# A change to a kernel

A Trainium2 kernel in raw Bass. Each change is traced through the code before it is run; then its result is given, and at the end why.

## The inputs

From the reference program:

~~~python
D_MODEL = 1024
BATCH = 1
SEQ = 256
DEPTH = 1
HEAD_DIM = 64
DA_HEADS = 4
DA_QK = DA_HEADS * 2 * HEAD_DIM
DA_V = DA_HEADS * 2 * HEAD_DIM
NA_HEADS = 8
NA_W = NA_HEADS * HEAD_DIM
GRID_W = 64
NA_ROWS = 8
NA_COLS = 16
Q_BLOCK = 128
D_FF = int(math.ceil(8 * D_MODEL / 3 / 256) * 256)
IN_COLS = 2 * DA_QK + DA_V + 3 * NA_W + 2 * D_MODEL
EPS = 1e-6
NEG = -1e30
MLA_HEADS = 8
MLA_NOPE_DIM = 64
MLA_ROPE_DIM = 32
MLA_QK_DIM = MLA_NOPE_DIM + MLA_ROPE_DIM
MLA_V_DIM = 64
MLA_WIDTH = MLA_HEADS * MLA_V_DIM
MLA_Q_RANK = 384
MLA_KV_RANK = 256
ROPE_THETA = 10000.0
GLA_HEADS = 4
GLA_DV = D_MODEL // 2
GLA_DK = GLA_DV // 2
GLA_HEAD_K = GLA_DK // GLA_HEADS
GLA_HEAD_V = GLA_DV // GLA_HEADS
GLA_GATE_RANK = 16
GLA_GATE_TAU = 16.0
GLA_CHUNK = 64
D_FF_2 = -(-8 * D_MODEL // (3 * 256)) * 256
NORM_EPS = 1e-6
IN_SIZES = (MLA_Q_RANK, MLA_KV_RANK, MLA_ROPE_DIM,
            GLA_DK, GLA_DK, GLA_DV, GLA_GATE_RANK, GLA_DV,
            D_MODEL, D_MODEL)
def setup_inputs(seed=0):
    out = dict(first_inputs(seed))
    for name, value in second_inputs(seed + 1).items():
        if name != "x":
            out[name + "_2"] = value
    return out
def setup_inputs(seed=0):
    import zlib
    import numpy as np
    out = dict(_drawn_inputs(seed))
    spreads = {}
    factors = {'subln_w': 3.056,
     'rpb': 2.714,
     'post_mix_w': 2.982,
     'pre_ffn_w': 3.124,
     'post_ffn_w': 4.538,
     'ln_mix_2': 6.456,
     'mla_norm_cq_2': 8.0,
     'mla_norm_ckv_2': 8.0,
     'gla_b_gate_2': 6.942,
     'gla_norm_2': 8.0,
     'ln_ffn_2': 16.566,
     'final_norm_2': 8.075}
    for name, (base, spread) in spreads.items():
        noise = np.random.default_rng([zlib.crc32(name.encode()), seed]).standard_normal(out[name].shape)
        drawn = base * np.exp(spread * noise) if base else spread * noise
        out[name] = __import__('jax').numpy.asarray(drawn.astype(out[name].dtype))
    for name, factor in factors.items():
        out[name] = (out[name] * factor).astype(out[name].dtype)
    return out
~~~

## The kernel

This version passes the check below. Parts that the changes do not touch are left out, as marked.

~~~python
import math
from contextlib import ExitStack
import concourse.bass as bass
from concourse import mybir
F32 = mybir.dt.float32
F32R = mybir.dt.float32r
BF16 = mybir.dt.bfloat16
I32 = mybir.dt.int32
U32 = mybir.dt.uint32
ALU = mybir.AluOpType
ACT = mybir.ActivationFunctionType
AX = mybir.AxisListType
P = 128
SEQ = 256
TOKS = SEQ // P
D = 1024
KD = D // P
D_FF = 2816
KF = D_FF // P
EPS = 1e-6
FAR = 1e30
BIG = 3e38
DA_HEADS, NA_HEADS, HD = 4, 8, 64
GRID, NA_ROWS, NA_COLS = 64, 8, 16
RPB_ROW, RPB_HEAD = 2 * NA_COLS - 1, (2 * NA_ROWS - 1) * (2 * NA_COLS - 1)
RPB_SPAN = 5 * RPB_ROW + GRID
MLA_H, NOPE, ROPE, MLA_QK, MLA_V = 8, 64, 32, 96, 64
Q_RANK, KV_RANK = 384, 256
GLA_H, GLA_DK, GLA_DV, GLA_CHUNK = 4, 64, 128, 64
LEVELS = (32, 16, 8, 4, 2, 1)
GAIN_COLS = {"pre_mix_w": (0, 8), "pre_ffn_w": (8, 8), "ln_mix_2": (16, 8), "ln_ffn_2": (24, 8),
             "mla_norm_cq_2": (32, 3), "mla_norm_ckv_2": (35, 2), "subln_w": (37, 1), "gla_norm_2": (38, 1)}
N_GAIN = 39
RING = 9
TILED = ("na", "mla")
PIECES = (slice(0, 512), slice(512, 768), slice(768, 1024))
SUPER = [
# ... lines 38 to 63 left out
SC = {s[0]: s for s in SUPER}
# ... lines 65 to 78 left out
PER = {"up5": 2, "up25": 2, "gla_qk": 2}
def banks(name):
    if name in ("up5", "up25"):
        return ((512, 0),)
    return ((384, 0), (304, 384)) if name == "latent" else tuple((p[2], p[3]) for p in SC[name][3])
FIRST, UNITS = {}, []
# ... lines 85 to 87 left out
def unit_of(name, kt):
    return FIRST[name] + kt // PER.get(name, 1)
def last_strip(name, kt):
    return (kt + 1) % PER.get(name, 1) == 0
def width_of(name):
    return sum(p[2] for p in SC[name][3])
def strips(u):
    name, kt = UNITS[u]
    w = width_of(name)
    return [(kt + j, j * w, w) for j in range(PER.get(name, 1))]
def loads(u):
    name, kt = UNITS[u]
    out = []
    for m, c, w, d in sorted(SC[name][3], key=lambda p: p[3]):
        if out and out[-1][0] == m and out[-1][2] + out[-1][3] == c:
            out[-1][3] += w
        else:
            out.append([m, kt, c, w, d])
    return out
def timeline(last=None):
    out = []
    def do(*step):
        return ("do",) + step
# ... lines 111 to 123 left out
    def run(name, sizes, after={}, halves=False):
        first, n = 0, SC[name][2]
        for size in sizes:
            for t in range(TOKS):
                kts = range(first, first + size)
                if halves and t == TOKS - 1 and first + size == n:
                    for b in range(3):
                        out.extend(("mm", name, t, kt, b) for kt in kts)
                        out.append(("take_half", name, t, b))
                    continue
                for kt in kts:
                    out.append(("mm", name, t, kt, None))
                    out.extend(after.get((t, kt), ()))
                if first + size == n:
                    out.append(("take", name, t))
            first += size
    def ffn(up, down, tag, nxt):
        def two_strips(j):
            return [do("ffn_turn", f"{up}{i}", t) for i in (j - 2, j - 1) for t in range(TOKS)]
        run(f"{up}0", [4, 4], {(0, 1): [do("stats", tag, 0)], (0, 2): [do("norm_turn", tag, 1)],
                               (1, 0): [do("stats", tag, 1)]})
        for j in range(1, 6):
            run(f"{up}{j}", [4, 4], {(1, 0): two_strips(j)} if j % 2 == 0 else {})
        after = {(1, 0): two_strips(6)}
        if up == "up":
            after[0, 5] = [do("rope_args")]
            after[0, 7] = [do("rope")]
            after[0, 9] = [do("masks")]
        if nxt:
            after[1, KF - 3] = [do("norm_turn", nxt, 0)]
        run(down, [4, 4, 4, 5, 5], after, halves=nxt is None)
# ... lines 155 to 184 left out
    FIRST_OF = ("share", "q_b_turn", "k_b_turn", "pv", "da_out", "heads_out", "pair", "turn_p", "combine", "score",
# ... lines 186 to 241 left out
def program(nc, known, last, ins, out):
    marks, counts, sems = {}, {}, {}
    steps = timeline(last)
    ctx = ExitStack()
    with ctx:
        def tick(name, key=None, by=1):
            if name not in sems:
                sems[name] = ctx.enter_context(nc.semaphore(name))
            counts[name] = counts.get(name, 0) + by
            marks[name, key] = counts[name]
            return sems[name], by
        def at(name, key=None):
            if name not in sems:
                sems[name] = ctx.enter_context(nc.semaphore(name))
            return sems[name], known.get((name, key), 1) if known else 1
        def last_of(name):
            return sems[name], counts[name]
        def sb(name, shape, dtype=F32, scope=ctx):
            return scope.enter_context(nc.sbuf_tensor(name, shape, dtype))
        hi = sb("weights_high", [P, RING, 1024], F32R)
        with ExitStack() as s:
            raw = sb("weights_raw", [P, RING, 1024], F32, s)
        lo = sb("weights_low", [P, RING, 1024], F32R)
        row = sb("row", [P, TOKS, D])
        hT = [sb("h_high", [P, KD, SEQ], F32R), sb("h_low", [P, KD, SEQ], F32R)]
        yT = [sb("y_high", [P, KD, SEQ], F32R), sb("y_low", [P, KD, SEQ], F32R)]
        gain = sb("gain", [P, D])
        ident = sb("ident", [P, P])
        stats = sb("stats", [P, 256])
        causal = sb("causal", [P, SEQ])
        upto = sb("sum_up_to", [P, P])
        after = sb("sum_after", [P, P])
        lmask = sb("level_mask", [P, 7, GLA_CHUNK])
        gcol = sb("gain_columns", [P, N_GAIN])
        grow = sb("gain_rows", [N_GAIN, P])
        half = sb("minus_half", [P, 4])
        lam = sb("lambda", [P, 4])
# ... lines 279 to 286 left out
        def sb1(name, shape, dtype=F32):
            return sb(name, shape, dtype, att1)
# ... lines 289 to 303 left out
        with ExitStack() as s:
# ... lines 305 to 312 left out
            ED = sb("level_decay", [P, 2, SEQ], F32, s)
            QE = sb("level_decay_2", [P, 2, SEQ], F32, s)
            gz, EDs = QE, (ED, QE, gl)
            AC = sb("gla_attn_parts", [P, 2, 4, GLA_CHUNK], F32, s)
            AT = sb("gla_attn_T", [P, TOKS, 2, 2, 2, GLA_CHUNK], F32, s)
            ST = sb("gla_states", [P, 3, 2, GLA_DV], F32, s)
        with ExitStack() as s:
            gb2 = sb("gates_b2", [P, TOKS, D], F32, s)
            q0T, k0T = (sb(f"{n}_latent_first", [MLA_QK, MLA_H, P], F32, s) for n in "qk")
            q1T = [sb(f"q_latent_{part}", [MLA_QK, MLA_H, P], F32R, s) for part in ("high", "low")]
            kmT = [sb(f"k_latent_{part}", [MLA_QK, MLA_H, SEQ], F32R, s) for part in ("high", "low")]
            PT2 = sb("probs_T_2", [P, 2, 512], F32, s)
        with ExitStack() as s:
            fT = [sb("f_high", [P, KF - KD, SEQ], F32R, s), sb("f_low", [P, KF - KD, SEQ], F32R, s)]
            fe = sb("silu_tmp", [P, 2, TOKS, 512], F32, s)
        with ExitStack() as s:
            sb("three_groups", [P, 11264], F32, s)
            ga2 = sb("gates_a2", [P, TOKS, D], F32, s)
            sil = sb("silu_og_probs_2", [P, TOKS, 512], F32, s)
            T2 = sil
            klr = sb("k_rope_gate_lr", [P, TOKS, ROPE + 16], F32, s)
            kr = klr[:, :, 0:ROPE].rearrange("p t (a d) -> p t a d", a=2)
            lrT = sb("gate_lr_T", [80, P], F32, s)
            ktm = sb("k_latent", [P, TOKS, MLA_H, MLA_QK], F32, s)
            vm = sb("v_latent", [P, TOKS, 512], F32, s)
            rt = sb("rope_tmp", [P, 2, MLA_H, 2, 16], F32, s)
            ob2 = sb("heads_2", [P, TOKS, 512], F32, s)
            gb_w = sb("gla_bias_bc", [P, 256], F32, s)
            wg2 = sb("gla_gate2", [80, 256], F32, s)
        acc = ctx.enter_context(nc.psum_tensor("acc", [P, 4, 512], F32))
        aux = [ctx.enter_context(nc.psum_tensor(f"aux{i}", [P, 512], F32)) for i in range(4)]
        def acc_of(t):
            return acc[:, 2 * t:2 * t + 2, :]
        free_col = [0]
        cols = {}
        def stat(key, n=1):
            if key not in cols:
                cols[key] = free_col[0]
                free_col[0] += n
                assert free_col[0] <= 256
            return stats[:, cols[key]:cols[key] + n]
        def operand(name, kt):
            if name in ("branch_a", "mla_o"):
                return yT, kt
            if name in ("branch_b", "gla_o"):
                return yT, 4 + kt
            if name == "uq":
                return yT, kt
            if name == "ukv":
                return yT, 3 + kt
            if name in ("down", "down2"):
                return (yT, kt) if kt < KD else (fT, kt - KD)
            return hT, kt
        OPERAND_READY = {"qk_a": "mix", "branch_a": "y_da", "branch_b": "y_na", "out": "merged", "up0": "ffn",
                         "latent": "mix2", "uq": "latent", "ukv": "latent", "gla_o": "y_gla", "mla_o": "y_mla",
                         "out2": "merged2", "up20": "ffn2"}
        TURN_READY = {"ffn": ("residual", "out"), "mix2": ("residual", "down"), "ffn2": ("residual", "out2")}
# ... lines 370 to 397 left out
        def ahead_of(i, early=0.0):
            n = used_before[i]
            while n < n_units and due[n] <= when[i] + early:
                n += 1
            return n
        names = [s_[0] for s_ in SUPER if FIRST[s_[0]] < n_units]
        def slot_free(u):
            name, kt = UNITS[u]
            return ("mm_done", (name, TOKS - 1)) if kt + PER.get(name, 1) == SC[name][2] else ("weights_used", u)
        def att_q(kind, hb, i, part=0):
            qt, n = divmod(i, 4)
            s_ = slice(qt * P, qt * P + P)
            if kind == "mla":
                return (q1T[part] if qt else q0T)[:, 2 * n + hb, :]
            return (qaT if kind == "da" else qbT)[part][hb * HD:hb * HD + HD, n, s_]
        def att_k(kind, hb, i, part=0):
            qt, n = divmod(i, 4)
            if kind == "mla":
                return (kmT[part] if qt else k0T)[:, 2 * n + hb, :]
            return (kaT if kind == "da" else kbT)[part][hb * HD:hb * HD + HD, n, :]
        def att_keys(kind, i):
            return (i // 4 + 1) * P if kind == "mla" else SEQ
        def paired(kind, i):
            return kind == "mla" and i < 4
        def first_col(kind, i, hb):
            return 256 * (i % 2) + 128 * hb if paired(kind, i) else 256 * hb
# ... lines 424 to 459 left out
        def scores(kind, i, hb):
            if kind == "mla":
                c = first_col(kind, i, hb)
                return aux[bank_of[kind, i]][:, c:c + att_keys(kind, i)]
            return aux[bank_of[kind, i - i % 2 + hb]][:, i % 2 * 256:i % 2 * 256 + SEQ]
# ... lines 465 to 470 left out
            def load_x(t, c, n):
                sp.dma_start(x[:, t, c:c + n], dram["x"][0, t * P:(t + 1) * P, c:c + n])\
                    .then_inc(*tick(f"x_loaded{t}_{c}", None, 16))
            def bc(ap, n=P):
                return ap.to_broadcast([n, ap.shape[-1]]) if ap.shape[0] == 1 else ap
            def load_small(dst, src, key):
                sp.dma_start(dst, src).then_inc(*tick("small_loaded", key, 16))
# ... lines 478 to 541 left out
        def _(act):
            split = [0]
            def advance(n):
                while split[0] < min(n, n_units):
# ... lines 546 to 557 left out
                    for kt, d, w in strips(u):
                        g = gain_col(UNITS[u][0], kt)
                        if g is not None:
                            act.wait_ge(*at("gains", int(g >= KD)))
                        nc.scalar.activation(hi[:, u % RING, d:d + w], raw[:, u % RING, d:d + w], ACT.Copy,
                                             scale=1.0 if g is None else gcol[:, g:g + 1])\
                            .then_inc(*tick("high_ready", (u, kt)))
                    split[0] += 1
            def turned_high(key, bank, n, dst, kt0, t, scale=1.0):
                act.wait_ge(*at("turned", key))
                nc.scalar.activation(dst[0][:, kt0:kt0 + n, t * P:(t + 1) * P],
                                     aux[bank][:, 0:n * P].rearrange("p (k s) -> p k s", k=n), ACT.Copy,
                                     scale=scale).then_inc(*tick("turned_high", key))
            def sum_squares(src, junk, key):
                nc.scalar.activation(junk, src, ACT.Square, accum_out=stat(("ss", key))).then_inc(
                    *tick("sumsq", key))
            def pre_norm(tag, t):
                sum_squares(x[:, t, :], row[:, t, :], (tag, t))
            def scaled(key, t):
                act.wait_ge(*at("rstd", (key, t)))
                return stat(("rstd", (key, t)))
            def take(name, t):
# ... lines 580 to 585 left out
                elif name in ("v_a_q_b", "k_b_v_b"):
                    act.wait_ge(*at("turned", ("qk_a", t, 1) if name == "v_a_q_b" else ("q_b", t)))
                    nc.scalar.activation(row[:, t, 0:512], a1 if name == "v_a_q_b" else a0, ACT.Copy,
                                         scale=scaled("mix", t)).then_inc(*tick("acc_act", (name, t)))
# ... lines 590 to 596 left out
                    nc.scalar.activation(g.rearrange("p (b c) -> p b c", b=2), acc_of(t), ACT.Tanh,
                                         scale=stat(("half", ("mix2", t)))).then_inc(*tick("acc_act", (name, t)))
                elif name in ("out", "down"):
                    junk = fe[:, 0, t, :].bitcast(BF16)
                    sum_squares(acc_of(t), junk.rearrange("p (b c) -> p b c", b=2), ("post_" + name, t))
                elif name.startswith("up"):
                    w = SC[name][3][0][2]
                    j = int(name[-1])
                    if j > 1:
                        act.wait_ge(*at("turned", (name[:-1] + str(j - 2), t)))
                    tag = "ffn2" if len(name) == 4 else "ffn"
                    act.wait_ge(*at("half", (tag, t)))
                    nc.scalar.activation(fe[:, j % 2, t, 0:w], a0[:, 0:w], ACT.Tanh, scale=stat(("half", (tag, t))))\
                        .then_inc(*tick("act", ("ffn_tanh", name, t)))
                elif name == "latent":
                    act.wait_ge(*at("acc_vec", ("latent", t)))
                    junk = ob2[:, t, :].bitcast(BF16)
                    for key, c in (("cq", slice(0, Q_RANK)), ("ckv", slice(Q_RANK, Q_RANK + KV_RANK))):
                        sum_squares(row[:, t, c], junk[:, c], (key, t))
# ... lines 616 to 622 left out
                elif name == "uq":
                    act.wait_ge(*at("turned", ("latent", t, 1)))
                    act.wait_ge(*at("minus_cq", t))
                    nc.scalar.activation(row[:, t, 0:768].rearrange("p (b c) -> p b c", b=2),
# ... lines 627 to 634 left out
                elif name == "down2":
                    act.wait_ge(*at("residual", (name, t, 1)))
                    sum_squares(x[:, t, :], row[:, TOKS - 1, :], ("final", t))
                    act.wait_ge(*at("vec", ("final_gained", "first")))
                    nc.scalar.activation(row[:, t, :], row[:, t, :], ACT.Copy, scale=scaled("final", t))\
                        .then_inc(*tick("normed_first"))
            def take_half(name, t, b):
                c = PIECES[b]
                if b < 2:
                    act.wait_ge(*at("residual", (name, t, b)))
                    sum_squares(x[:, t, c], fe[:, 0, b, 0:c.stop - c.start], ("final", t, b))
                else:
                    act.wait_ge(*at("vec", ("final_gained", b)))
                    nc.scalar.activation(row[:, t, 640:D], row[:, t, 640:D], ACT.Copy,
                                         scale=scaled("final", t)).then_inc(*tick("normed_right"))
                    act.wait_ge(*at("normed_right"))
                    act.dma_start(out[0, t * P:(t + 1) * P, 640:D], row[:, t, 640:D])\
                        .then_inc(*tick("stored_right", None, 16))
            GAIN = {"ffn": ("down", "post_ffn_w"), "mix2": ("final", "final_norm_2")}
            def step(kind, *a):
# ... lines 655 to 679 left out
                elif kind == "qk_a_turn":
                    t, = a
                    act.wait_ge(*at("turned", ("qk_a", t, 1)))
                    nc.scalar.activation(kaT[0][:, :, t * P:(t + 1) * P],
                                         aux[2 * t + 1][:, :].rearrange("p (k s) -> p k s", k=4), ACT.Copy)\
                        .then_inc(*tick("turned_out", ("k_a", t)))
                elif kind == "q_b_turn":
                    t, = a
                    act.wait_ge(*at("turned", ("q_b", t)))
                    nc.scalar.activation(qbT[0][:, :, t * P:(t + 1) * P],
                                         aux[bank_of["q_b", t]][:, :].rearrange("p (k s) -> p k s", k=4),
                                         ACT.Copy, scale=-HD ** -0.5).then_inc(*tick("turned_out", ("q_b", t)))
                elif kind == "k_b_turn":
                    t, = a
                    act.wait_ge(*at("turned", ("k_b", t)))
                    nc.scalar.activation(kbT[0][:, :, t * P:(t + 1) * P],
                                         aux[bank_of["k_b", t]][:, :].rearrange("p (k s) -> p k s", k=4), ACT.Copy)\
                        .then_inc(*tick("turned_out", ("k_b", t)))
                elif kind == "score":
                    kind, i = a
                    n = att_keys(kind, i)
                    T = probs[kind]
# ... lines 702 to 708 left out
                elif kind == "turn_p" and paired(a[0], a[1]):
                    kind, i = a
                    if i % 2 == 0:
                        marks["turned_out", ("p", kind, i)] = counts["turned_out"] + 1
                        return
                    act.wait_ge(*at("turned", ("p", kind, i)))
                    if i >= 2:
                        act.wait_ge(*at("pv_done", (kind, i - 2)))
# ... lines 717 to 720 left out
                elif kind == "turn_p":
                    kind, i = a
                    act.wait_ge(*at("turned", ("p", kind, i)))
                    if i >= 2:
                        act.wait_ge(*at("pv_done", (kind, i - 2)))
# ... lines 726 to 731 left out
                elif kind == "da_out":
# ... lines 733 to 735 left out
                    nc.scalar.activation(row[:, qt, 512 + n * P:512 + n * P + P], aux[bank_of["da", i]][:, 0:P],
                                         ACT.Copy).then_inc(*tick("act", ("da_out", i)))
                    if i >= 2:
                        act.wait_ge(*at("sumsq", ("da_head", i - 2)))
# ... lines 740 to 745 left out
                elif kind == "heads_out" and a[0] in TILED:
                    kind, i = a
                    qt, n = divmod(i, 4)
                    if paired(kind, i):
# ... lines 750 to 753 left out
                        nc.scalar.activation(yT[0][:, n - 1:n + 1, qt * P:(qt + 1) * P],
                                             aux[bank_of[kind, i]][:, 0:2 * P].rearrange("p (k s) -> p k s", k=2),
                                             ACT.Copy).then_inc(*tick("turned_high", ("heads", kind, i)))
                        return
                    act.wait_ge(*at("pv_done", (kind, i)))
                    nc.scalar.activation(yT[0][:, {"na": 4, "mla": 0}[kind] + n, qt * P:(qt + 1) * P],
                                         aux[bank_of[kind, i]][:, 0:P], ACT.Copy)\
                        .then_inc(*tick("turned_high", ("heads", kind, i)))
                elif kind == "turn_y":
                    kind, t = a
                    turned_high(("y", kind, t), bank_of["y", kind, t], 4, yT, {"da": 0, "na": 4, "mla": 0, "gla": 4}[kind], t)
                elif kind == "ffn_turn":
                    name, t = a
                    j = int(name[-1])
                    n = SC[name][3][0][2] // P
                    f = (yT, 4 * j) if j < 2 else (fT, 4 * j - KD)
                    turned_high((name, t), (2 * j + t) % 4, n, f[0], f[1], t)
                elif kind == "latent_turn":
                    t, = a
                    turned_high(("latent", t, 0), 2 * t, 4, yT, 0, t)
                    turned_high(("latent", t, 1), 2 * t + 1, 1, yT, 4, t)
                elif kind == "gla_qk_turn":
                    t, = a
                    act.wait_ge(*at("turned", ("gla_qk", t)))
                    for T, c, s in ((gqT, 0, GLA_DK ** -0.5), (gkT, 256, 1.0)):
                        i = nc.scalar.activation(T[:, :, t * P:(t + 1) * P],
# ... lines 780 to 782 left out
                elif kind == "gate_lr_turn":
                    t, = a
                    act.wait_ge(*at("turned", ("lr", t)))
                    nc.scalar.activation(lrT[64 * t:64 * t + 16, :], aux[2 - t][0:16, 0:P], ACT.Copy)\
                        .then_inc(*tick("turned_out", ("lr", t)))
# ... lines 788 to 811 left out
                elif kind == "attn_blocks":
                    act.wait_ge(*at("vec", ("level", len(LEVELS) - 1)))
                    for c in range(2):
                        s = slice(c * 64, c * 64 + 64)
                        for hb in range(2):
                            nc.scalar.activation(AT[s, :, :, hb, c, :].rearrange("p t f i -> p (t f) i"),
                                                 AC[s, hb, :, :], ACT.Copy).then_inc(*tick("act", "attn_blocks"))
                elif kind == "gla_output":
                    t, = a
                    act.wait_ge(*at("gla_done", ("out", t)))
                    for hb in range(2):
                        nc.scalar.activation(ob2[:, t, :].rearrange("p (f h e) -> p f h e", f=2, h=2)[:, :, hb, :],
                                             aux[bank_of["out", t, hb]][:, 0:2 * P].rearrange("p (f e) -> p f e", f=2),
                                             ACT.Copy).then_inc(*tick("act", ("gla_raw", t)))
                    act.wait_ge(*at("act", ("gla_raw", t)))
                    nc.scalar.activation(gqk[:, t, :], ob2[:, t, :], ACT.Square)\
                        .then_inc(*tick("act", ("gla_sq", t)))
                elif kind == "mla_turn":
                    t, = a
                    for b in range(4):
                        act.wait_ge(*at("turned", ("mla", t, b)))
                        heads = slice(4 * (b % 2), 4 * (b % 2) + 4)
                        first = (k0T if b > 1 else q0T)[:, heads, :]
                        dst = (kmT[0][:, heads, P:SEQ] if b > 1 else q1T[0][:, heads, :]) if t else first
                        nc.scalar.activation(dst,
                                             aux[b][0:MLA_QK, :].rearrange("p (k s) -> p k s", k=4), ACT.Copy)\
                            .then_inc(*tick("turned_high" if t else "turned_out", ("mla", t, b)))
                elif kind == "mla_split":
                    act.wait_ge(*at("turned_out", ("mla", 0, 3)))
                    for h in range(2):
                        heads = slice(4 * h, 4 * h + 4)
                        nc.scalar.activation(kmT[0][:, heads, 0:P], k0T[:, heads, :], ACT.Copy)\
                            .then_inc(*tick("turned_high", ("mla_first", h)))
            def load_gains(name):
                c, n = GAIN_COLS[name]
                src = ins[name].rearrange("a (n p) -> (a n) p", p=P)
                act.dma_start(grow[c:c + n, :], src).then_inc(
                    *tick("first_gain" if c == 0 else "gain_rows", None, 16))
# ... lines 850 to 873 left out
        def _(pe):
# ... lines 875 to 877 left out
            def operand_key(tag, t):
                if tag.startswith("y_"):
                    return ("y", tag[2:], t)
                return (tag, t, 1)
            def fill(n):
                for _ in range(n):
                    nc.tensor.transpose(aux[2][:, 0:P], ident[:, :], ident[:, :])
            def fill_zeros(n):
                for _ in range(n):
                    nc.tensor.matmul(aux[2][:, 0:P], row[:, 0, 0:P], row[:, 0, 0:P], start=True, stop=True)
            def into(bank):
                if bank in reader:
                    pe.wait_ge(*at(*reader[bank]))
            def turn(key, bank, tiles, read):
                into(bank)
                for n, src in enumerate(tiles):
                    w = src.shape[-1]
                    i = nc.tensor.transpose(aux[bank][0:w, n * P:(n + 1) * P], src, ident[:, :])
                i.then_inc(*tick("turned", key))
                reader[bank] = read
            def slices(ap, n):
                return [ap[:, k * P:(k + 1) * P] for k in range(n)]
            ACC_READ = {"qk_a": ("acc_act",), "v_a_q_b": ("acc_act", "acc_vec"), "k_b_v_b": ("acc_act", "acc_vec"),
                        "gate_a2": ("acc_act",), "gate_b2": ("acc_act",), "gla_qk": ("acc_act",),
                        "uq": ("acc_act",), "ukv": ("acc_act", "acc_vec")}
            NORMED = ("mix", "merged", "ffn", "mix2", "merged2", "ffn2")
            def first_products():
                def passes(t, lhs, w):
                    for b in range(2):
                        c = slice(512 * b, 512 * b + 512)
                        if t == 0 and lhs is hT[0]:
                            pe.wait_ge(*at("high_ready" if w is hi else "low_ready", (0, 0) if b else "left"))
                        i = nc.tensor.matmul(acc[:, 2 * t + b, :], lhs[:, 0, t * P:(t + 1) * P], w[:, 0, c],
                                             start=(lhs is hT[0] and w is hi), stop=False)
                    return i
# ... lines 913 to 917 left out
                passes(0, hT[0], lo)
                pe.wait_ge(*at("turned_high", ("x", 1, 0)))
                passes(1, hT[0], hi)
                passes(1, hT[0], lo)
                pe.wait_ge(*at("turned_low", ("x", 1, 0)))
                passes(1, hT[1], hi).then_inc(*tick("weights_used", 0))
            def product(name, t, kt, half_):
# ... lines 925 to 930 left out
                if kt == 0:
                    for s in acc_reader.get(t, ()):
                        pe.wait_ge(*at(*s))
                    if tag in NORMED:
                        pe.wait_ge(*at("turned_high", (tag, t, 0)))
                        late_low = ("turned_low", (tag, t, 0))
                    elif tag:
                        pe.wait_ge(*at("turned_low", operand_key(tag, t)))
                if (name, kt) == ("qk_a", 2):
                    pe.wait_ge(*at("turned_low", ("x", t, 1)))
                if kt == 4 and tag in NORMED:
                    pe.wait_ge(*at("turned_low", (tag, t, 1)))
                if name in ("down", "down2") and kt % 4 == 0:
                    pe.wait_ge(*at("turned_low", (name.replace("down", "up") + str(kt // 4), t)))
                if t == 0:
                    pe.wait_ge(*at("high_ready", (u, kt) if u else "left"))
                (xh, xl), k0 = operand(name, kt)
                sl = slice(t * P, (t + 1) * P)
                if late_low and name != "qk_a":
                    passes = ((xh, hi), (xh, lo), (xl, hi))
                else:
                    passes = ((xh, hi), (xl, hi), (xh, lo))
                for n, (lhs, w) in enumerate(passes):
# ... lines 954 to 988 left out
            def step(kind, *a):
# ... lines 990 to 1066 left out
                elif kind == "turn_p":
                    kind, i = a
                    T = probs[kind]
# ... lines 1070 to 1081 left out
                    if wait_pair:
                        marks["turned", ("p", kind, i)] = counts["turned"] + 1
                        return
                    m.then_inc(*tick("turned", ("p", kind, i)))
                    reader[bank] = ("turned_out", ("p", kind, i))
                elif kind == "pv":
# ... lines 1088 to 1120 left out
                        return
                    reader[bank] = ("turned_low", ("heads", kind, i))
                elif kind == "turn_y":
                    kind, t = a
                    src = {"gla": ob2[:, t, :], "mla": ob2[:, t, :], "da": ob1[:, t, :],
                           "na": row[:, t, 512:1024]}[kind]
                    pe.wait_ge(*at("vec", ("y", kind, t)))
                    turn(("y", kind, t), bank_of["y", kind, t], slices(src, 4), ("turned_low", ("y", kind, t)))
                elif kind == "ffn_turn":
                    name, t = a
                    pe.wait_ge(*at("acc_vec", (name, t)))
                    j = int(name[-1])
                    turn((name, t), (2 * j + t) % 4, slices(fe[:, j % 2, t, :], SC[name][3][0][2] // P),
                         ("turned_low", (name, t)))
                elif kind == "latent_turn":
                    t, = a
                    pe.wait_ge(*at("acc_vec", ("latent", t)))
                    turn(("latent", t, 0), 2 * t, slices(row[:, t, 0:512], 4), ("turned_low", ("latent", t, 0)))
                    turn(("latent", t, 1), 2 * t + 1, slices(row[:, t, 512:640], 1), ("turned_low", ("latent", t, 1)))
                elif kind == "gla_qk_turn":
                    t, = a
                    pe.wait_ge(*at("acc_act", ("gla_qk", t)))
                    turn(("gla_qk", t), 2 + t, slices(gqk[:, t, :], 4), ("turned_out", ("gla_qk", t)))
# ... lines 1144 to 1193 left out
                elif kind == "gla_state":
                    pe.wait_ge(*at("vec", "kdec"))
                    into(2)
                    into(3)
                    pe.wait_ge(*at("acc_vec", ("gla_v_og", 1)))
                    for c, b, col in ((0, 2, 0), (2, 2, 256), (1, 3, 0)):
                        r = slice((c % 2) * 64, (c % 2) * 64 + 64)
# ... lines 1201 to 1244 left out
            fill_zeros(7)
            pe.wait_ge(*at("pool", "ident"))
            pe.wait_ge(*at("first_gain"))
            nc.tensor.transpose(aux[3][:, 0:KD], grow[0:KD, :], ident[0:KD, 0:KD]).then_inc(*tick("gains_turned", 0))
            reader[3] = ("gains", 0)
            for st in steps:
# ... lines 1251 to 1258 left out
        def _(dve):
# ... lines 1260 to 1282 left out
            def then(i):
                i.then_inc(*tick("vec_chain"))
                dve.wait_ge(*last_of("vec_chain"))
            def signal(i, name, key, wait=False):
                i.then_inc(*tick(name, key))
                if wait:
                    dve.wait_ge(*last_of(name))
            def turned_low(key, bank, n, dst, kt0, t, scale=1.0):
                dve.wait_ge(*at("turned_high", key))
                s = slice(t * P, (t + 1) * P)
                nc.vector.scalar_tensor_tensor(dst[1][:, kt0:kt0 + n, s],
                                               aux[bank][:, 0:n * P].rearrange("p (k s) -> p k s", k=n), scale,
                                               dst[0][:, kt0:kt0 + n, s].bitcast(F32), ALU.mult, ALU.subtract)\
                    .then_inc(*tick("turned_low", key))
            def first_strips(k, bank, key):
                high, low = (part[:, k:k + 2, 0:P] for part in hT)
                src = aux[bank][:, 0:2 * P].rearrange("p (k s) -> p k s", k=2)
                dve.wait_ge(*at("turned", key))
                signal(nc.vector.tensor_copy(high, src), "turned_high_vec", key, True)
                nc.vector.tensor_tensor(low, src, high.bitcast(F32), ALU.subtract).then_inc(*tick("turned_low", key))
            def scaled(key, t):
                dve.wait_ge(*at("rstd", (key, t)))
                return stat(("rstd", (key, t)))
            def bcast(ap, n):
                return ap.rearrange("p (k o) -> p k o", o=1).to_broadcast([P, ap.shape[1], n])
            def residual(name, t, c, b):
                src = aux[0][:, 0:256] if b == 2 else acc[:, 2 * t + b, :]
                signal(nc.vector.tensor_tensor(x[:, t, c], src, x[:, t, c], ALU.add), "residual", (name, t, b))
# ... lines 1311 to 1408 left out
                    signal(nc.vector.scalar_tensor_tensor(s, s, 1.0, a1, ALU.add, ALU.mult), "acc_vec", (name, t))
# ... lines 1410 to 1420 left out
            def step(kind, *a):
# ... lines 1422 to 1464 left out
                elif kind == "qk_a_turn":
                    t, = a
                    dve.wait_ge(*at("turned", ("qk_a", t, 0)))
                    s = slice(t * P, (t + 1) * P)
                    signal(nc.vector.tensor_tensor(
# ... lines 1470 to 1489 left out
                elif kind == "score":
                    kind, i = a
                    qt, n = divmod(i, 4)
                    T = probs[kind]
# ... lines 1494 to 1500 left out
                    if i >= 2:
                        dve.wait_ge(*at("turned", ("p", kind, i - 2)))
                    elif kind == "na":
                        dve.wait_ge(*at("turned", ("p", "da", 6 + i)))
                    for hb in range(2):
                        if kind == "da":
# ... lines 1507 to 1517 left out
                elif kind == "combine":
                    i, = a
                    T = T1[:, i % 2, :]
# ... lines 1521 to 1537 left out
                elif kind == "share":
# ... lines 1539 to 1541 left out
                    T = probs[kind][:, i % 2, :]
# ... lines 1543 to 1549 left out
                elif kind == "heads_out" and a[0] in TILED:
                    kind, i = a
                    qt, n = divmod(i, 4)
                    if paired(kind, i):
                        if i % 2 == 0:
                            return
                        s = slice(qt * P, (qt + 1) * P)
                        dve.wait_ge(*at("turned_high", ("heads", kind, i)))
                        nc.vector.tensor_tensor(yT[1][:, n - 1:n + 1, s], aux[bank_of[kind, i]][:, 0:2 * P]
                                                .rearrange("p (k s) -> p k s", k=2),
# ... lines 1560 to 1563 left out
                        return
                    dve.wait_ge(*at("turned_high", ("heads", kind, i)))
                    k, s = {"na": 4, "mla": 0}[kind] + n, slice(qt * P, (qt + 1) * P)
                    nc.vector.tensor_tensor(yT[1][:, k, s], aux[bank_of[kind, i]][:, 0:P], yT[0][:, k, s].bitcast(F32),
                                            ALU.subtract).then_inc(*tick("turned_low", ("heads", kind, i)))
                    if n == 3:
                        marks["turned_low", ("y", kind, qt)] = counts["turned_low"]
                elif kind == "turn_y":
                    kind, t = a
                    turned_low(("y", kind, t), bank_of["y", kind, t], 4, yT, {"da": 0, "na": 4, "mla": 0, "gla": 4}[kind], t)
                elif kind == "ffn_turn":
                    name, t = a
                    j = int(name[-1])
                    n = SC[name][3][0][2] // P
                    f = (yT, 4 * j) if j < 2 else (fT, 4 * j - KD)
                    turned_low((name, t), (2 * j + t) % 4, n, f[0], f[1], t)
                elif kind == "latent_turn":
                    t, = a
                    turned_low(("latent", t, 0), 2 * t, 4, yT, 0, t)
                    turned_low(("latent", t, 1), 2 * t + 1, 1, yT, 4, t)
                elif kind == "rope_k":
                    dve.wait_ge(*at("acc_vec", ("latent", TOKS - 1)))
                    r = rt[:, 0, 0:4, :, :].rearrange("p (n t) a d -> p n t a d", n=2)
                    then(nc.vector.tensor_tensor(r[:, 0, :, :, :], kr[:, :, :, :], cos2[:, :, :, :], ALU.mult))
                    then(nc.vector.tensor_tensor(r[:, 1, :, 0, :], kr[:, :, 1, :], sin[:, :, :], ALU.mult))
# ... lines 1589 to 1591 left out
                elif kind == "rotate":
# ... lines 1593 to 1598 left out
                    A = rt[:, 0, :, :, :].rearrange("p h a d -> p h (a d)")
                    B = rt[:, 1, :, :, :].rearrange("p h a d -> p h (a d)")
# ... lines 1601 to 1699 left out
                elif kind == "mla_split":
                    for b in range(4):
                        heads = slice(4 * (b % 2), 4 * (b % 2) + 4)
                        src = aux[b][0:MLA_QK, :].rearrange("p (k s) -> p k s", k=4)
                        high, low = (part[:, heads, P:SEQ] if b > 1 else part[:, heads, :]
                                     for part in (kmT if b > 1 else q1T))
                        dve.wait_ge(*at("turned_high", ("mla", 1, b)))
                        nc.vector.tensor_tensor(low, src, high.bitcast(F32), ALU.subtract)\
                            .then_inc(*tick("turned_low", ("mla", 1, b)))
                    for h in range(2):
                        heads = slice(4 * h, 4 * h + 4)
                        high, low = (part[:, heads, 0:P] for part in kmT)
                        dve.wait_ge(*at("turned_high", ("mla_first", h)))
                        nc.vector.tensor_tensor(low, k0T[:, heads, :], high.bitcast(F32), ALU.subtract)\
                            .then_inc(*tick("turned_low", ("mla_first", h)))
# ... lines 1715 to 1765 left out
            def then(i):
                i.then_inc(*tick("pool_chain"))
                pool.wait_ge(*last_of("pool_chain"))
            def done(i, name, key):
                i.then_inc(*tick(name, key))
                pool.wait_ge(*last_of(name))
            def rstd(sem, key, n, width=1):
                pool.wait_ge(*at(sem, key))
                ms = stat(("ms", key), width)
                then(g.tensor_scalar(ms, stat(("ss", key), width), 1.0 / n, EPS, ALU.mult, ALU.add))
                done(g.tensor_tensor(stat(("rstd", key), width), ms, half[:, 0:width], ALU.pow), "rstd", key)
            def halves(key, square):
                r, h = stat(("rstd", key)), stat(("half", key))
                done(g.tensor_scalar(h, r, 0.5, 0.0, ALU.mult, ALU.add), "half", key)
                if square:
                    done(g.tensor_tensor(stat(("half_square", key)), h, r, ALU.mult), "half_square", key)
            def latent_rstd(key, n):
                t = key[1]
                pool.wait_ge(*at("sumsq", key))
                ms, ev = stat(("ms", key)), stat(("eps", ("mix2", t)))
                then(g.tensor_scalar(ms, stat(("ss", key)), 1.0 / n, 0.0, ALU.mult, ALU.add))
                then(g.tensor_tensor(ms, ms, ev, ALU.add))
                done(g.tensor_tensor(stat(("rstd", key)), ms, half[:, 0:1], ALU.pow), "rstd", key)
                if key[0] == "cq":
                    done(g.tensor_scalar(stat(("minus", key)), stat(("rstd", key)), -1.0, 0.0, ALU.mult, ALU.add),
                         "minus_cq", t)
            def take(name, t):
                if name in ("out", "down"):
                    rstd("sumsq", ("post_" + name, t), D)
                elif name == "latent":
                    latent_rstd(("cq", t), Q_RANK)
                    latent_rstd(("ckv", t), KV_RANK)
                elif name == "down2":
                    rstd("sumsq", ("final", t), D)
            def take_half(name, t, b):
                key = ("final", t)
                if b < 2:
                    pool.wait_ge(*at("sumsq", ("final", t, b)))
                    part = stat(("part", key))
                    done(g.tensor_scalar(part, stat(("ss", ("final", t, b))), 1.0 / D, part if b else EPS,
                                         ALU.mult, ALU.add), "half_mean", t)
                else:
                    pool.wait_ge(*at("sumsq_vec", key))
                    done(g.tensor_tensor(stat(("rstd", key)), stat(("ms", key)), half[:, 0:1], ALU.pow), "rstd", key)
# ... lines 1810 to 1895 left out
_INS = ['x', 'pre_mix_w', 'w_in', 'b_gate', 'lambda_q1', 'lambda_k1', 'lambda_q2', 'lambda_k2', 'subln_w', 'rpb',
# ... lines 1897 to 1900 left out
LAST = 2
def kernel(**inputs):
# ... lines 1903 to 1907 left out
    for _ in range(2):
        nc = _bacc.Bacc("TRN2", target_bir_lowering=False, num_devices=1)
        arrays, args = {}, {}
        for name in _INS:
# ... lines 1912 to 1916 left out
            args[name] = nc.dram_tensor(f"in_{name}_dram", a.shape, _mybir.dt.from_np(a.dtype),
                                        kind="ExternalInput").ap()
        out = nc.dram_tensor("out_0_dram", (1, SEQ, D), _mybir.dt.float32, kind="ExternalOutput").ap()
# ... lines 1920 to 1923 left out
~~~

## The check

Each version is built for the chip and then run in the instruction-level simulator with its race detector on. The run must end, and the outputs must be finite and agree with the reference within bounds. A version can fail by a data race, a semaphore race, a deadlock, NaN or inf, wrong values, a read of memory that it has not written, or a refusal by the build. The simulator fills memory that was never written with NaN and refuses most reads of bytes that still belong to an earlier tile.

## Change 1, to the kernel above

~~~diff
--- before.py
+++ after.py
@@ -266,6 +266,8 @@
         hT = [sb("h_high", [P, KD, SEQ], F32R), sb("h_low", [P, KD, SEQ], F32R)]
         yT = [sb("y_high", [P, KD, SEQ], F32R), sb("y_low", [P, KD, SEQ], F32R)]
         gain = sb("gain", [P, D])
+        with ExitStack() as s:
+            ident_r = sb("ident_as_f32r", [P, P], F32R, s)
         ident = sb("ident", [P, P])
         stats = sb("stats", [P, 256])
         causal = sb("causal", [P, SEQ])
@@ -324,6 +326,8 @@
             PT2 = sb("probs_T_2", [P, 2, 512], F32, s)
         with ExitStack() as s:
             fT = [sb("f_high", [P, KF - KD, SEQ], F32R, s), sb("f_low", [P, KF - KD, SEQ], F32R, s)]
+            with ExitStack() as s2:
+                fe_r = sb("silu_as_f32r", [P, 2, TOKS, 512], F32R, s2)
             fe = sb("silu_tmp", [P, 2, TOKS, 512], F32, s)
         with ExitStack() as s:
             sb("three_groups", [P, 11264], F32, s)
@@ -1130,8 +1134,12 @@
                     name, t = a
                     pe.wait_ge(*at("acc_vec", (name, t)))
                     j = int(name[-1])
-                    turn((name, t), (2 * j + t) % 4, slices(fe[:, j % 2, t, :], SC[name][3][0][2] // P),
-                         ("turned_low", (name, t)))
+                    into((2 * j + t) % 4)
+                    for n in range(SC[name][3][0][2] // P):
+                        i = nc.tensor.transpose(aux[(2 * j + t) % 4][:, n * P:(n + 1) * P].bitcast(F32R),
+                                                fe_r[:, j % 2, t, n * P:(n + 1) * P], ident_r[:, :])
+                    i.then_inc(*tick("turned", (name, t)))
+                    reader[(2 * j + t) % 4] = ("turned_low", (name, t))
                 elif kind == "latent_turn":
                     t, = a
                     pe.wait_ge(*at("acc_vec", ("latent", t)))
~~~

### Trace

1. Hunks in order.
 - Hunk 1 adds `ident_r`, F32R [128,128], in a closed scope before `ident`.
 - Hunk 2 adds `fe_r`, F32R [128,2,2,512], in a closed inner scope before `fe`.
 - Hunk 3 replaces the `turn` call of PE `ffn_turn` by open code: `into`, transposes of `fe_r` against `ident_r` into `aux[...].bitcast(F32R)`, the `turned` tick and the `reader` entry.

2. Addresses. `ident_r` takes 128*4 = 512 bytes per partition, is released, and `ident` then takes 512 bytes from the same point. `fe_r` takes 2*2*512*4 = 8192 bytes right after both halves of `fT`, is released, and `fe` takes the same 8192. The kernel's `raw` and `lo` have this shape too: equal size, first one released. The total use does not grow, because each alias has exactly the size of its successor.

3. Who writes the bytes? No instruction writes under the names `fe_r` or `ident_r`. The bytes of `ident` are awaited by `pe.wait_ge(*at("pool", "ident"))` before the step loop. The bytes of `fe` come from ScalarE, `nc.scalar.activation(fe[:, j % 2, t, 0:w], ...)`, and then VectorE, with tick `("acc_vec", (name, t))`. That VectorE write is left out. The PE keeps `pe.wait_ge(*at("acc_vec", (name, t)))`, so the bytes are present and complete if memory is tracked by address.

4. Trips.
 - `up0`, t=0: j=0, bank 0, w=512, four transposes into columns 0, 128, 256, 384, reading `fe_r[:,0,0,...]`.
 - `up3`, t=1: j=3, bank (6+1)%4 = 3, slot 1, four tiles.
 - `up5`, t=1: D_FF is 2816 = 5*512+256, so w is 256, giving two tiles, bank 11%4 = 3. Only columns 0 to 255 are filled, and `turned_low` reads `0:n * P` with n=2.
 All sources are 128 wide, so the old `aux[bank][0:w, ...]` equals `[:, ...]`.

5. Do the semaphores change? The old helper did `into(bank)`, one increment on the last transpose, and `reader[bank] = read`. The open code does the same with the same key and bank. The Trainium skill states that PE matmuls complete in program order, so one increment on the last transpose covers all four. ScalarE waits on `turned`, and VectorE on `turned_high`. The counts stay equal.

6. Is `fe` overwritten too early? `if j > 1: act.wait_ge(*at("turned", (name[:-1] + str(j - 2), t)))` guards the slot. For `up2` it awaits `up0`'s transposes, which now read `fe_r`. The same physical bytes are protected, so no unordered pair appears. The junk write for "down" into `fe[:, 0, t, :]` comes after the product has consumed the last `turned_low`, hence after every transpose.

7. Legality. Source, identity and output are all F32R, 4-byte, at element-aligned addresses. TensorE reads SBUF and writes PSUM. Per the Trainium skill's PSUM page, transposes write the input dtype uncast, so an F32R view of an F32 bank matches. Each output lies in one 2 KiB bank. F32R matmul operands already occur in `product`. A remaining question is whether the build insists that F32R operands be written as F32R. The bytes here are written through F32 tensors under other names, so a check by name finds no F32 producer of `fe_r`. A check by address might object. The Trainium skill does not say.

8. Values. Are low mantissa bits lost? The kernel uses F32R writes as a rounding step: `turned_high` stores the rounded part and `turned_low` subtracts it from the bank. If the F32R transpose rounded, the bank would already hold the high part and low would become zero, so the silu product would lose the precision that three passes preserve. If the transpose moves bits, the bank still holds full F32 and both parts are unchanged. The uncast-output statement favours moving bits, though it does not promise unrounded input.

9. Readers of the bank. ScalarE and VectorE read `aux[bank]` as F32, 4-byte bits written as F32R. Nothing is reinterpreted at a different width, and the ones in `ident` are exact in any rounding. A finite input gives a finite output.

10. Weighing. Addresses, ordering, counts and shapes close. Two doubts remain: refusal of unrounded F32R operands, and rounding inside the transpose. The riskiest access is the read of `fe_r`. It is ordered by the retained `acc_vec` wait, and its value rests on a transpose being uncast data movement. The forecast leans to a pass, with wrong values next and refusal close behind.

Verdict before the run: it passes the check (chance of passing: 56 in 100).

### Result

The version read memory that it had not written, or went out of bounds.

~~~text
RuntimeError: Attempt to read data for sbuf tensor ident_as_f32r (id: 15) accessed memory that's potentially conflicting with
  - ident (line 260, 
~~~

## Trying a fix

The message says that a read through sbuf tensor `ident_as_f32r`, id 15, touches memory that may conflict with `ident`. Its line 260 belongs to `ident`, and the text is cut after that. Change 1 set this off with `ident_r = sb("ident_as_f32r", [P, P], F32R, s)` in a scope that closes before `ident` is allocated. Both take 512 bytes per partition at one place, but `ident` is the later owner. The transpose in `ffn_turn` then reads the released name. `fe_r` has the same allocation pattern: its 8192 bytes pass to `fe` before any read. The repair has to keep the F32R transposes and read through the names that own the bytes. Bitcasting `fe` and `ident` at the transpose does that, without new writes or copies, so both aliases can go.

~~~diff
--- before.py
+++ after.py
@@ -267,6 +267,4 @@
         yT = [sb("y_high", [P, KD, SEQ], F32R), sb("y_low", [P, KD, SEQ], F32R)]
         gain = sb("gain", [P, D])
-        with ExitStack() as s:
-            ident_r = sb("ident_as_f32r", [P, P], F32R, s)
         ident = sb("ident", [P, P])
         stats = sb("stats", [P, 256])
@@ -327,6 +325,4 @@
         with ExitStack() as s:
             fT = [sb("f_high", [P, KF - KD, SEQ], F32R, s), sb("f_low", [P, KF - KD, SEQ], F32R, s)]
-            with ExitStack() as s2:
-                fe_r = sb("silu_as_f32r", [P, 2, TOKS, 512], F32R, s2)
             fe = sb("silu_tmp", [P, 2, TOKS, 512], F32, s)
         with ExitStack() as s:
@@ -1138,5 +1134,6 @@
                     for n in range(SC[name][3][0][2] // P):
                         i = nc.tensor.transpose(aux[(2 * j + t) % 4][:, n * P:(n + 1) * P].bitcast(F32R),
-                                                fe_r[:, j % 2, t, n * P:(n + 1) * P], ident_r[:, :])
+                                                fe[:, j % 2, t, n * P:(n + 1) * P].bitcast(F32R),
+                                                ident[:, :].bitcast(F32R))
                     i.then_inc(*tick("turned", (name, t)))
                     reader[(2 * j + t) % 4] = ("turned_low", (name, t))
~~~

The transposes now read `fe` and `ident` under their own names, so neither read meets a released tensor. Addresses, waits, `turned` counts and bank readers stay as they were. Two risks remain that the first fault may have hidden: the build may refuse an F32R operand whose named producer wrote F32, which the separate names concealed, and the transpose may round its input so that the low parts vanish. Both are real, and a pass is only somewhat likelier than not. Chance of passing: 57 in 100.

The patched version was refused by the build.

~~~text
DOES NOT COMPILE: [INTERNAL_ERROR] [NCC_INLA001] Unhandled exception with message: === BIR verification failed ===
Reason: Instruction output is consumed by FP32r matmult I-3473 but is not rounded to FP32r
Instruction: I-8027
Opcode: TensorScalarAffineSelect
Instruction Source: (TensorScalarAffineSelect: I-8027)Source Kernel "kernel:"File "kernel.py",line 1872
Output index: 0
Argument AP:
Access Pattern: [[128,128],[1,128]]
Offset: 0
Memory Location: {ident}@SB<0,135296>(128x512)#Internal DebugInfo: <ident||[128, 128]>
[cut]
~~~

### A second try, on top of the first

The first fault no longer shows, but the patch fell short: it exposed operands that were never rounded. The build names FP32r matmult I-3473; I-8027, offset 0 and SB<0,135296> belong to the affine select at line 1872 that writes `ident` as F32. `fe` has an F32 writer too, the Tanh activation. The message is cut after the memory location. The F32R transposes of change 1 thus need operands really written as F32R. Rounding `fe` once would lose what `turned_low` must recover. VectorE therefore has to write a rounded high part, the rounded remainder and a rounded identity. The PE can then transpose both parts by F32R products with that identity and sum them in the bank. `fe_l` over `fe` repeats the `raw` and `lo` pattern, now with its own write before each read.

~~~diff
--- before.py
+++ after.py
@@ -325,5 +325,10 @@
         with ExitStack() as s:
             fT = [sb("f_high", [P, KF - KD, SEQ], F32R, s), sb("f_low", [P, KF - KD, SEQ], F32R, s)]
+            with ExitStack() as s2:
+                fe_l = sb("silu_low", [P, 2, TOKS, 512], F32R, s2)
             fe = sb("silu_tmp", [P, 2, TOKS, 512], F32, s)
+            sb("silu_gap", [P, 2048], F32, s)
+            fe_h = sb("silu_high", [P, 512], F32R, s)
+            ident_r = sb("ident_rounded", [P, P], F32R, s)
         with ExitStack() as s:
             sb("three_groups", [P, 11264], F32, s)
@@ -1131,9 +1136,12 @@
                     pe.wait_ge(*at("acc_vec", (name, t)))
                     j = int(name[-1])
+                    pe.wait_ge(*at("vec", ("silu_parts", name, t)))
                     into((2 * j + t) % 4)
                     for n in range(SC[name][3][0][2] // P):
-                        i = nc.tensor.transpose(aux[(2 * j + t) % 4][:, n * P:(n + 1) * P].bitcast(F32R),
-                                                fe[:, j % 2, t, n * P:(n + 1) * P].bitcast(F32R),
-                                                ident[:, :].bitcast(F32R))
+                        c = slice(n * P, (n + 1) * P)
+                        nc.tensor.matmul(aux[(2 * j + t) % 4][:, c], fe_h[:, c], ident_r[:, :],
+                                         start=True, stop=False)
+                        i = nc.tensor.matmul(aux[(2 * j + t) % 4][:, c], fe_l[:, j % 2, t, c], ident_r[:, :],
+                                             start=False, stop=True)
                     i.then_inc(*tick("turned", (name, t)))
                     reader[(2 * j + t) % 4] = ("turned_low", (name, t))
@@ -1582,4 +1590,13 @@
                     n = SC[name][3][0][2] // P
                     f = (yT, 4 * j) if j < 2 else (fT, 4 * j - KD)
+                    if j == 0 and t == 0:
+                        dve.wait_ge(*at("pool", "ident"))
+                        signal(nc.vector.tensor_copy(ident_r[:, :], ident[:, :]), "vec", ("ident_r", name), True)
+                    dve.wait_ge(*at("acc_vec", (name, t)))
+                    signal(nc.vector.tensor_copy(fe_h[:, 0:n * P], fe[:, j % 2, t, 0:n * P]),
+                           "vec", ("silu_high", name, t), True)
+                    signal(nc.vector.tensor_tensor(fe_l[:, j % 2, t, 0:n * P], fe[:, j % 2, t, 0:n * P],
+                                                   fe_h[:, 0:n * P].bitcast(F32), ALU.subtract),
+                           "vec", ("silu_parts", name, t), True)
                     turned_low((name, t), (2 * j + t) % 4, n, f[0], f[1], t)
                 elif kind == "latent_turn":
~~~

Every F32R operand now has its own F32R write, and high plus low restores the value in PSUM. The single `fe_h` slot is rewritten only after the preceding `turned_low`, hence after its products. The new 2560 bytes lie, by the printed sizes, over `ga2`, which is idle in both feed-forward parts; the 36864 bytes of that scope grow to 47616, below the last group. Left-out lines could still hold a live neighbour or an order that deadlocks, so a pass is likely, not sure. Chance of passing: 66 in 100.

The patched version passed the check.

The run confirms that the patched version builds and agrees with the reference within bounds; it was not run on a chip. It cures both faults. It gives up the transpose instruction for two F32R products against a rounded identity per tile, and it orders more: each `ffn_turn` on the PE waits for VectorE's split, and one `fe_h` slot serves every strip. The try says that high plus low restores the value. The run shows only agreement within bounds. That `ga2` is idle there, and that the order cannot deadlock, rested on left-out lines. No hunk was tested alone.

## Why change 1 failed

The rule for the first fault comes from the stated check: most reads through a tensor are refused when its bytes belong to another one. The first try blamed the released name, but release alone is not the fault. `fe_l` is released before `fe` is allocated in the same way, and its reads passed because VectorE writes those bytes under that name first. Before the change, `turn` read `fe` and `ident` under the names through which they were written.

For that conflict only the checker objects. The bytes are the same, and the `pool` and `acc_vec` waits are kept.

The first try showed a second fault, with a rule that the build applies to an output like that of the affine select here: when an FP32r matmult consumes it, it has to be rounded to FP32r by the instruction that writes it. The transpose falls under this rule, and a `bitcast` at the read does not meet it. In the changed version the separate names likely hid this, since nothing wrote under them.

The Trainium skill's PSUM page says that transposes write the input dtype uncast. Whether an F32R transpose keeps every mantissa bit on a chip is not run.

The trace in hindsight. Step 3 went wrong. It found that "No instruction writes under the names `fe_r` or `ident_r`" and then let the read through "if memory is tracked by address". The stated check had already settled that condition.

Step 2 leaned on `raw` and `lo` as the same shape. They share an allocation pattern, but that does not settle who wrote the bytes. The printed ScalarE code reads `raw[:, u % RING, d:d + w]` in a version that passes, so a write under that name must stand in the left-out lines, while `ident_r` and `fe_r` are never written at all.

Step 7 asked whether the build wants F32R operands written as F32R. The first try answered yes. The step missed that an absent producer, that of `ident_r`, was itself the nearer fault. Step 10 dropped the ownership doubt and kept refusal and rounding. It also called the read of `fe_r` the riskiest access and did not weigh the read of `ident_r`.

The rounding doubt of step 8 was not tested. The patched version sums a high and a low part by products and has no F32R transpose.

To carry over. When a change makes a second tensor over another's bytes to get a new dtype, find a write under that very name before each read that the simulator checks, which is most of them, with no write under the other name to those bytes in between. Equal addresses and a kept wait do not satisfy this simulator's ownership check. For F32R operands written by an instruction like the affine select here, find also that the write itself rounds to F32R; a bitcast at the read does not.
